# A change to a kernel

A Trainium2 kernel in raw Bass. Each change is traced through the code before it is run; then its result is given, and at the end why.

## The inputs

From the reference program:

~~~python
D_MODEL = 1024
BATCH = 1
SEQ = 256
DEPTH = 2
N_A_LAYERS = DEPTH // 2
N_B_LAYERS = DEPTH - N_A_LAYERS
DN_ALPHA = (2 * DEPTH) ** 0.25
DN_BETA = (8 * DEPTH) ** -0.25
LN_EPS = 1e-5
SSM_EXPAND = 2
SSM_D_INNER = SSM_EXPAND * D_MODEL
SSM_HEAD_DIM = 64
SSM_HEADS = SSM_D_INNER // SSM_HEAD_DIM
SSM_GROUPS = 4
SSM_STATE = 128
SSM_CONV = 4
SSM_CHUNK = 128
SSM_CONV_DIM = SSM_D_INNER + 2 * SSM_GROUPS * SSM_STATE
SSM_IN_DIM = SSM_D_INNER + SSM_CONV_DIM + SSM_HEADS
ATTN_HEAD_DIM = 64
ATTN_GROUPS = ((128, 1, 6), (512, 4, 5), (2048, 16, 5))
ATTN_HEADS = sum(g[2] for g in ATTN_GROUPS)
ATTN_WIDTH = ATTN_HEADS * ATTN_HEAD_DIM
ATTN_BLOCK = 128
N_BUCKETS = 32
MAX_DISTANCE = 2048
MOE_GROUPS = 4
MOE_EXPERTS_PER_GROUP = 8
MOE_TOP_K = 2
MOE_D_FF = 512
kernel_name = 'yoco_ssd_dilated_attn_hmoe'
~~~

The reference program's inputs, by name, type and shape:

~~~text
x: float32 [1, 256, 1024]
ssm_in_w: float32 [1, 1024, 5152]
ssm_conv_w: float32 [1, 4, 3072]
ssm_conv_b: float32 [1, 3072]
ssm_dt_bias: float32 [1, 32]
ssm_a_log: float32 [1, 32]
ssm_d: float32 [1, 32]
ssm_norm_w: float32 [1, 2048]
ssm_out_w: float32 [1, 2048, 1024]
kv_w: float32 [1024, 2048]
attn_q_w: float32 [1, 1024, 1024]
attn_o_w: float32 [1, 1024, 1024]
rel_bias: float32 [32, 16]
moe_group_w: float32 [2, 1024, 4]
moe_group_b: float32 [2, 4]
moe_expert_w: float32 [2, 4, 1024, 8]
moe_expert_b: float32 [2, 4, 8]
moe_gate_w: float32 [2, 4, 8, 1024, 512]
moe_up_w: float32 [2, 4, 8, 1024, 512]
moe_down_w: float32 [2, 4, 8, 512, 1024]
ln_g: float32 [2, 2, 1024]
ln_b: float32 [2, 2, 1024]
~~~

## The kernel

This version passes the check below. Parts that the changes do not touch are left out, as marked.

~~~python
import numpy as np
import concourse.bass as bass
from concourse import mybir
from contextlib import ExitStack
F32 = mybir.dt.float32
F32R = mybir.dt.float32r
ALU = mybir.AluOpType
ACT = mybir.ActivationFunctionType
AX = mybir.AxisListType
P = 128
D = 1024
S = 256
TB = S // P
KD = D // P
# ... lines 15 to 21 left out
E = 32
# ... lines 23 to 25 left out
NITEM = 44
assert CAND == P and NITEM >= E + (2 * S - E) // CAP + 5
RING = 6
SLOT = 4096
# ... lines 30 to 40 left out
C_ID, C_TRI, C_STRI, C_ONE, C_IOTA = 136, 264, 392, 520, 648
# ... lines 42 to 45 left out
C_LNB = C_LNG + 4 * KD
C_EXP = C_LNB + 4 * KD
C_THR = C_EXP + 1
C_K = C_THR + 1
C_END = C_K + 1
R_DTB, R_AL, R_DS, R_RB = 0, 32, 64, 96
R_END = R_RB + 2 * RC
def program(nc, x, xT, consts, rows, in_w, out_w, kv_w, q_w, o_w, bias_pack, gate_w, up_w, down_w,
            ln_g, ln_b, out):
    ctx = ExitStack()
    with ctx:
        def sem(name):
            return ctx.enter_context(nc.semaphore(name))
        arena_words = 28400
        with nc.sbuf_tensor("split_ring", [P, RING, SLOT], F32R) as split_ring:
            pass
        ring = ctx.enter_context(nc.sbuf_tensor("ring", [P, RING, SLOT], F32))
        with nc.sbuf_tensor("split_arena", [P, arena_words], F32R) as split_arena:
# ... lines 64 to 66 left out
        bank = [ctx.enter_context(nc.psum_tensor(f"bank{i}", [P, 512], F32)) for i in range(8)]
# ... lines 68 to 73 left out
        cst = take(C_END)
# ... lines 75 to 84 left out
        ones = cst[:, C_ONE:C_ONE + P]
# ... lines 86 to 121 left out
        hidT = take(512).rearrange("p (k c) -> p k c", k=4)
        selc = take(TB * P).rearrange("p (t c) -> p t c", t=TB)
        slot_gate = take(2)
# ... lines 125 to 134 left out
        tablesT = take(2 * TB * P)
        is_item = take(NITEM)
# ... lines 137 to 139 left out
        selT = split_arena[:, selT_at:selT_at + S]
        y_high = split_arena[:, yhigh_at:yhigh_at + D]
        y_low = split_arena[:, ylow_at:ylow_at + D]
# ... lines 143 to 148 left out
        v = take(TB * D).rearrange("p (t d) -> p t d", t=TB)
        osb = take(TB * D).rearrange("p (t d) -> p t d", t=TB)
# ... lines 151 to 162 left out
        small = ctx.enter_context(nc.sbuf_tensor("small", [P, 2, NITEM + 1], mybir.dt.int32))
        idx = ctx.enter_context(nc.sbuf_tensor("idx", [P, 32], mybir.dt.uint32))
        first = ctx.enter_context(nc.sbuf_tensor("first", [P, 2, 2], mybir.dt.int32))
        dec_flat = dec.rearrange("p c r i -> p (c r i)")
# ... lines 167 to 172 stand in the diff
        ln_in = sem("ln_in")
        dve_c, act_c, pool_c = sem("dve_c"), sem("act_c"), sem("pool_c")
        dt_mm, dt_a, dt_b, dt_c, dt_dve, acs_mm, dt_ready = (sem(n) for n in (
            "dt_mm", "dt_a", "dt_b", "dt_c", "dt_dve", "acs_mm", "dt_ready"))
        x_split = sem("x_split")
        w_high, w_low_p, w_low_v = sem("w_high"), sem("w_low_p"), sem("w_low_v")
        ch_mm, ch_seed, ch_conv, ch_silu = sem("ch_mm"), sem("ch_seed"), sem("ch_conv"), sem("ch_silu")
        cb_mm, cb_ready, btok_mm, btok_ready = sem("cb_mm"), sem("cb_ready"), sem("btok_mm"), sem("btok_ready")
        xt_mm, xt_ready = sem("xt_mm"), sem("xt_ready")
        dec_mm, dec_sub, dec_exp, dec_ready = sem("dec_mm"), sem("dec_sub"), sem("dec_exp"), sem("dec_ready")
        z_mm, z_ready, xw_ready, xd_ready = sem("z_mm"), sem("z_ready"), sem("xw_ready"), sem("xd_ready")
        st_mm, st_ready, yd_mm, yo_mm, y_gated, y_sq, y_ready = (sem(n) for n in (
            "st_mm", "st_ready", "yd_mm", "yo_mm", "y_gated", "y_sq", "y_ready"))
        yT_mm, yT_ready, yT_rest = sem("yT_mm"), sem("yT_ready"), sem("yT_rest")
        tb_mm, tb_row, tb_out, tb_in = sem("tb_mm"), sem("tb_row"), sem("tb_out"), sem("tb_in")
        var_ready, rstd_ready = sem("var_ready"), sem("rstd_ready")
        mix_mm = sem("mix_mm")
        h_ready = sem("h_ready")
        h_final = [sem(f"h_final{t}") for t in range(TB)]
        xn_ready = sem("xn_ready")
        hT_mm = sem("hT_mm")
        hT_a, hT_v = sem("hT_a"), sem("hT_v")
        aT_rest = sem("aT_rest")
        out_done = sem("out_done")
        att = {n: sem("att_" + n) for n in (
            "proj", "ev_a", "ev_v", "score", "negmax", "prob", "pt", "ptc", "pv", "oc",
# ... lines 199 to 208 stand in the diff
            n = [0]
            def link(ins):
                n[0] += 1
                ins.then_inc(s, 1)
                eng.wait_ge(s, n[0])
            return link
        def slab(w, i, k):
# ... lines 216 to 221 stand in the diff
        pre += [(J_Z + 2 * i, wide, slab(in_w, 6 + i, KD)) for i in range(4)]
        pre += [(J_OUT + 2 * i, tall, slab(out_w, i, 4)) for i in range(4)]
        mid = [(J_ATT + 2 * i, wide, slab(w, c, KD)) for i, (w, c) in enumerate((
            (kv_w, 0), (q_w, 0), (kv_w, 2), (kv_w, 3), (kv_w, 1), (q_w, 1)))]
        mid += [(J_ATT + 12 + 2 * i, tall, slab(o_w, i, 4)) for i in (0, 1)]
        def unit_buffer(u):
            kind, n = UNITS[u][:2]
            if kind == "V":
                return v[:, n % 2, (n // 2) * 512:(n // 2 + 1) * 512]
            return (kT if kind == "K" else qT)[:, n, :]
        def further_pairs(eng, L):
            return eng.value_load(small[0:1, L, NITEM:NITEM + 1], min_val=3, max_val=NITEM // 2 - 3)
        def first_two(eng, L):
            return [eng.value_load(first[0:1, L, i:i + 1], min_val=0, max_val=E - 1) for i in range(2)]
        def split_low(eng, unit, i, done):
            eng.wait_ge(w_high, i)
            unit.tensor_tensor(w_split[:, i % NSPLIT, 1], wide(J_IN + i // 4)[:, :, (i % 4) * P:(i % 4 + 1) * P],
                               w_split[:, i % NSPLIT, 0], ALU.subtract).then_inc(done, 1)
        @block.sync
        def _(sp):
            sp.dma_start(hT[:, :, :], xT).then_inc(x_in, 16)
            sp.dma_start(wide(0)[:, :, 0:P], slab(in_w, 0, KD)[:, :, 0:P]).then_inc(x_in, 16)
# ... lines 244 to 268 stand in the diff
                    load(j, shape, src)
                else:
                    sp.dma_start(wide(0)[:, :, P:512], slab(in_w, 0, KD)[:, :, P:512]).then_inc(w_full[0], 16)
                    sp.dma_start(cst[:, :], consts).then_inc(c_in, 16)
            pairs0 = load_moe(0, J_MOE0, 0)
            for j, shape, src in mid:
                load(j, shape, src, pairs0)
            load_moe(1, J_MOE1, pairs0)
            for t in range(TB):
                sp.wait_ge(h_final[t], 1)
                sp.dma_start(out[0, t * P:(t + 1) * P, :], h[:, t, :]).then_inc(out_done, 16)
            sp.wait_ge(out_done, 16 * TB)
        def filled(eng, j, pairs=None):
# ... lines 282 to 294 stand in the diff
            n = 16 * ((j + 1) // RING) + 4 * (c + 1)
            eng.wait_ge(w_full[(j + 1) % RING], n if pairs is None else pairs * 16 + n)
            here = slice(c * CH, (c + 1) * CH)
            unit.tensor_tensor(split_ring[:, j % RING, here], ring[:, j % RING, here],
                               split_ring[:, (j + 1) % RING, here], ALU.subtract).then_inc(done, 1)
        def high_low(j, k_tiles):
            return [split_ring[:, jj % RING, :].rearrange("p (k n) -> p k n", k=k_tiles) for jj in (j + 1, j)]
# ... lines 302 to 305 left out
        def token_transposes(pe, src, first_bank, done):
            for k in range(KD):
                for t in range(TB):
                    b = bank[first_bank + k // 2]
                    c = (k % 2) * S + t * P
                    last = nc.tensor.transpose(b[:, c:c + P], src[:, t, k * P:(k + 1) * P], ident)
# ... lines 312 to 314 left out
        def _(pe):
            mm = nc.tensor.matmul
            pe.wait_ge(x_in, 32)
            def channel_tile(i):
# ... lines 319 to 323 left out
                if i == 0:
                    for k in range(KD):
                        last = mm(bank[0][:, 0:S], wide(j)[:, k, 0:P], hT[:, k, :], start=k == 0, stop=k == KD - 1)
                else:
# ... lines 328 to 334 left out
                    for n, (w, a) in enumerate(((high, xT_high), (high, xT_low), (low, xT_high))):
                        for k in range(KD):
                            last = mm(bank[i % 2][:, 0:S], w[:, k, :], a[:, k, :], start=n == 0 and k == 0,
# ... lines 338 to 344 stand in the diff
                    pe.wait_ge(xt_ready, i - 1)
                for t in range(TB):
                    last = nc.tensor.transpose(bank[4 + i % 2][:, t * P:(t + 1) * P],
                                               xcm[:, i % 2, t * P:(t + 1) * P], ident)
                last.then_inc(xt_mm, 1)
            for i in range(8):
                channel_tile(i)
                if i == 1:
                    pe.wait_ge(c_in, 16)
                    for t in range(TB):
                        for k in range(KD):
                            last = mm(bank[6][:, t * NH:(t + 1) * NH], hT[:, k, t * P:(t + 1) * P],
                                      cst[:, C_DTW + k * NH:C_DTW + (k + 1) * NH], start=k == 0, stop=k == KD - 1)
                    last.then_inc(dt_mm, 1)
                    for L in range(2):
                        for k in range(KD):
                            c, b = C_RW + (L * KD + k) * RC, C_LNB + 2 * L * KD + k
                            mm(bank[7][:, 400 + L * RC:400 + (L + 1) * RC], cst[:, b:b + 1].to_broadcast([P, P]),
                               cst[:, c:c + RC], start=k == 0, stop=k == KD - 1)
                    pe.wait_ge(b_in, 16)
                    mm(bank[7][0:AH, 0:384], bp[:, 768:768 + AH], bp[:, 0:384], start=True,
# ... lines 366 to 368 left out
            for t in range(TB):
                mm(bank[7][:, t * NH:(t + 1) * NH], tri, dts[:, 2, t, :], start=True, stop=True)
            mm(bank[7][:, 64:64 + NH], ones, dts[:, 2, 0, :], start=True, stop=True).then_inc(acs_mm, 1)
# ... lines 372 to 397 left out
            def z_tile(g, t):
# ... lines 399 to 403 left out
                for k in range(KD):
                    if k % 2 == 0:
                        pe.wait_ge(piece_low, 4 * g + k // 2 + 1)
                    for n, (a, w) in enumerate(((xT_high, w_high_), (xT_low, w_high_), (xT_high, w_low_))):
                        mm(bank[2 + t][:, :], a[:, k, t * P:(t + 1) * P], w[:, k, :], start=k == 0 and n == 0,
# ... lines 409 to 414 left out
            for g in range(G):
# ... lines 416 to 419 left out
                for c in range(TB):
                    for r in range(HG):
                        b = bank[4 + 2 * c + r // 4]
                        a = dts[:, 2, c, g * HG + r:g * HG + r + 1]
                        last = mm(b[:, (r % 4) * P:(r % 4 + 1) * P], a.to_broadcast([P, P]), tri,
                                  start=True, stop=True)
                last.then_inc(dec_mm, 1)
                z_tile(g, 1)
# ... lines 428 to 434 stand in the diff
                if g:
                    y_transposes(g - 1, 6)
                pe.wait_ge(dec_ready, g + 1)
                for c in range(TB):
                    for r in range(HG):
                        last = mm(bank[c][:, r * HD:(r + 1) * HD], dec[:, c, r, :],
# ... lines 441 to 444 left out
                mm(bank[3][:, :], bcT[:, G + g, P:2 * P], stT[:, :], start=True, stop=True).then_inc(yo_mm, 1)
            pe.wait_ge(yT_rest, 12)
            def out_block(i, tiles, halves=(0, 1)):
# ... lines 448 to 452 left out
                for t in tiles:
                    for n, (a, w) in enumerate(((yT_high, w_high_), (yT_high, w_low_), (yT_low, w_high_))):
                        for c in halves:
                            last = mm(bank[4 + 2 * t + c][:, :], a[:, i, t * P:(t + 1) * P],
                                      w[:, i % 4, c * 512:(c + 1) * 512], start=i == 0 and n == 0,
                                      stop=i == 15 and n == 2, skip_group_check=True)
                return last
# ... lines 460 to 466 stand in the diff
            pe.wait_ge(yT_rest, 16)
            def last_blocks(t):
                for c in range(2):
# ... lines 470 to 474 left out
            def router_logits(L, t):
                first_bank = t_bank(2 * L) + 2 * t
                for half in range(2):
                    if t == 0:
                        pe.wait_ge(hT_a, 5 * L + half + 1)
                    else:
                        pe.wait_ge(hT_v if half else hT_a, 3 * L + 1 if half else 5 * L + 3)
                    for k in range(4 * half, 4 * half + 4):
                        c = C_RW + (L * KD + k) * RC
                        last = mm(bank[logit_bank(L)][:, t * RC:(t + 1) * RC], hT[:, k, t * P:(t + 1) * P], cst[:, c:c + RC],
                                  start=k == 0, stop=k == KD - 1)
                last.then_inc(moe[L]["logit"], 1)
# ... lines 487 to 490 left out
                    last = nc.tensor.transpose(b[:, (k % 4) * P:(k % 4 + 1) * P], h[:, t, k * P:(k + 1) * P], ident)
                    if k % 4 == 3:
                        last.then_inc(hT_mm, 1)
# ... lines 494 to 503 stand in the diff
            def normed():
                for t in range(TB):
                    pe.wait_ge(xn_ready, TB + t + 1)
# ... lines 507 to 511 left out
            def gather(m, half, wait):
                pe.wait_ge(m["sel"], wait)
                for k in range(4):
                    for t in range(TB):
                        d = (4 * half + k) * P
# ... lines 517 to 538 stand in the diff
                for t in range(TB):
                    nc.tensor.transpose(bank[7][:, t * P:(t + 1) * P], selc[:, t, :], ident)
                for t in range(TB):
                    last = mm(bank[7][:, S:S + 1], selg[:, t, :], ones[:, 0:1], start=t == 0, stop=t == TB - 1)
                last.then_inc(m["slot_turned"], 1)
                if following:
# ... lines 545 to 548 left out
                last.then_inc(m["hid_turned"], 1)
                if following:
                    gather(m, 1, q + 2)
                pe.wait_ge(m["hidT"], q + 1)
                def combine(c):
                    if c == 0:
                        pe.wait_ge(m["selT"], q + 1)
                    pe.wait_ge(m["y_high"], q * 2 + (c + 1))
                    pe.wait_ge(m["y_low"], q * 2 + (c + 1))
                    cc = slice(c * 512, (c + 1) * 512)
                    for t, _, b in COMBINE[2 * c:2 * c + 2]:
                        mm(bank[b][:, :], selT[:, t * P:(t + 1) * P], y_high[:, cc], start=True, stop=False)
                        mm(bank[b][:, :], selT[:, t * P:(t + 1) * P], y_low[:, cc], start=False,
                           stop=True).then_inc(m["comb"], 1)
                for c in range(2):
                    for k in range(4):
# ... lines 565 to 584 stand in the diff
                pe.wait_ge(m["mask"], L + 1)
                mask = rt[:, 0:TB * E].rearrange("p (t e) -> p t e", t=TB)
                b = bank[4]
                mm(b[:, 0:E], stri, mask[:, 0, :], start=True, stop=True)
                mm(b[:, E:2 * E], stri, mask[:, 1, :], start=True, stop=False)
                mm(b[:, E:2 * E], ones, mask[:, 0, :], start=False, stop=True)
                for i in range(NBLK):
                    for t in range(TB):
                        last = mm(b[i * E:(i + 1) * E, 2 * E:2 * E + 1], mask[:, t, :], ones[:, 0:1],
                                  start=t == 0, stop=t == TB - 1)
                last.then_inc(m["rank"], 1)
                pe.wait_ge(h_ready, L * 2 + 1)
                gather(m, 0, 1)
                pe.wait_ge(m["active"], L + 1)
                active = rt[:, 380:381]
                mm(bank[5][:, 0:1], stri, active, start=True, stop=True).then_inc(m["place"], 1)
                gather(m, 1, 1)
                pe.wait_ge(m["table"], L + 1)
                for a in range(2):
                    for t in range(TB):
# ... lines 605 to 623 stand in the diff
            turn_normed(0, 1)
            router_logits(0, 1)
            pairs0 = experts(0, J_MOE0, None)
            normed()
            def project(u):
                kind, n, j, first, last_use = UNITS[u]
# ... lines 630 to 632 left out
                for n3, (w, a) in enumerate(((w_high_, aT_high), (w_low_, aT_high), (w_high_, aT_low))):
                    if u == 0 and n3 == 2:
                        pe.wait_ge(aT_rest, 4)
                    for k in range(KD):
                        if first and n3 == 0 and k % 2 == 0:
# ... lines 638 to 641 left out
                        if kind == "V":
                            last = mm(bank[u % 2][:, :], a[:, k, (n % 2) * P:(n % 2 + 1) * P], w[:, k, :], **ends)
                        else:
# ... lines 645 to 651 stand in the diff
            def scores(n):
                projected(UNIT_OF_HEADS[n // 2])
                if n >= 2:
                    pe.wait_ge(att["prob"], n - 1)
                b, r, k = bank[4 + n % 2], HD * (n % 2), n // 2
                mm(b[:, 0:P], qT[r:r + HD, k, 0:P], kT[r:r + HD, k, 0:P], start=True, stop=True)
                mm(b[:, P:P + S], qT[r:r + HD, k, P:S], kT[r:r + HD, k, :], start=True,
# ... lines 659 to 667 left out
            def values(n):
# ... lines 669 to 673 left out
                mm(b[:, c:c + HD], pT[:, n % 2, 0:P], v[:, 0, n2:n2 + HD], start=True, stop=True)
                mm(b[:, c + HD:c + P], pT[:, n % 2, P:2 * P], v[:, 0, n2:n2 + HD], start=True, stop=False)
                mm(b[:, c + HD:c + P], pT[:, n % 2, 2 * P:3 * P], v[:, 1, n2:n2 + HD], start=False,
                   stop=True).then_inc(att["pv"], 1)
            for kind, n in ATT_ORDER:
                if kind == "project":
                    project(n)
                elif kind == "scores":
                    scores(n)
                elif kind == "turn":
# ... lines 684 to 689 left out
            def o_block(k, tiles, halves=(0, 1)):
# ... lines 691 to 696 left out
                for t in tiles:
                    for n, (a, w) in enumerate(((oT_high, w_high_), (oT_high, w_low_), (oT_low, w_high_))):
                        for c in halves:
                            last = mm(bank[2 * t + c][:, :], a[:, k, t * P:(t + 1) * P],
                                      w[:, k % 4, c * 512:(c + 1) * 512], start=k == 0 and n == 0,
                                      stop=k == KD - 1 and n == 2, skip_group_check=True)
# ... lines 703 to 715 stand in the diff
            router_logits(1, 1)
            experts(1, J_MOE1, pairs0)
        @block.gpsimd
        def _(pool):
# ... lines 720 to 730 left out
            for g in range(G):
                heads = slice(g * HG, (g + 1) * HG)
# ... lines 733 to 765 left out
            for n, st in enumerate((lnst, lnst, lnst2, lnst)):
                if n == 1:
                    pool.wait_ge(moe[0]["route"], 1)
# ... lines 769 to 790 left out
        def _(act):
# ... lines 792 to 815 left out
            def seed(i):
# ... lines 817 to 819 left out
                A(conv_acc[:, i % 2, :], bank[i % 2][:, 0:S], ACT.Identity, scale=cw(chan[i], 3),
                  bias=cst[:, C_CB + chan[i]:C_CB + chan[i] + 1]).then_inc(ch_seed, 1)
# ... lines 822 to 858 left out
            def yT_copy(g, first_bank):
                act.wait_ge(yT_mm, g + 1)
                for i in range(4 * g, 4 * g + 4):
                    A(yT_high[:, i, :], bank[first_bank + (i % 4) // 2][:, (i % 2) * S:(i % 2 + 1) * S], ACT.Copy,
                      scale=cst[:, C_NW + i:C_NW + i + 1]).then_inc(yT_ready, 1)
# ... lines 864 to 894 left out
            def copy_turned(L, t, half):
                act.wait_ge(hT_mm, 8 * L + 2 * t + half + 1)
                A(hT[:, 4 * half:4 * half + 4, t * P:(t + 1) * P],
                  bank[t_bank(2 * L) + 2 * t + half][:, :].rearrange("p (k s) -> p k s", k=4), ACT.Copy).then_inc(hT_a, 1)
            def copy_hT():
                for i in (0, 2):
                    act.wait_ge(hT_mm, 4 + i + 1)
                    for k in (2 * i, 2 * i + 1):
                        g, b = C_LNG + KD + k, C_LNB + KD + k
                        A(hT[:, k, :], bank[4 + i][:, (k % 2) * S:(k % 2 + 1) * S], ACT.Identity,
                          scale=cst[:, g:g + 1], bias=cst[:, b:b + 1])
                        last = A(aT_high[:, k, :], bank[4 + i][:, (k % 2) * S:(k % 2 + 1) * S], ACT.Identity,
                                 scale=cst[:, g:g + 1], bias=cst[:, b:b + 1])
                    last.then_inc(hT_a, 1)
            def copy_exT(m, n):
                act.wait_ge(m["gathered"], n * 2 - 1)
# ... lines 911 to 917 stand in the diff
                act.wait_ge(m["slot_gate"], q + 1)
                act.wait_ge(m["added"], q * 4 + 1)
                A(selT, bank[7][:, 0:S], ACT.Copy).then_inc(m["selT"], 1)
                if following:
                    copy_exT(m, q + 2)
                for c in range(2):
# ... lines 924 to 933 stand in the diff
                    for chunk in (2, 3):
                        high_chunk(act, J_ATT, chunk, q + 1)
            def experts(L, base, before):
                m = moe[L]
                act.wait_ge(m["gsub"], L + 1)
                ge = rt[:, 64:72]
                A(ge, ge, ACT.Exp).then_inc(m["gexp"], 1)
                act.wait_ge(m["dsub"], L + 1)
                A(rt[:, 72:74], rt[:, 72:74], ACT.Exp).then_inc(m["dexp"], 1)
                copy_exT(m, 1)
                act.wait_ge(m["turned"], L + 1)
                A(tablesT, bank[6][:, :], ACT.Copy).then_inc(m["turnedc"], 1)
                act.wait_ge(h_ready, L * 2 + 1)
                A(yacc[:, :, :], h[:, :, :], ACT.Copy, scale=ALPHA).then_inc(m["added"], 1)
                act.wait_ge(m["route"], L + 1)
                further = further_pairs(act, L)
                with act.Fori(0, further) as q:
                    expert_pair(m, base, q, before, True)
                expert_pair(m, base, further, before, False)
                return further + 1
# ... lines 954 to 957 left out
            pairs0 = experts(0, J_MOE0, None)
# ... lines 959 to 1013 left out
        def _(dve):
# ... lines 1015 to 1039 left out
            def likely_experts(L):
# ... lines 1041 to 1059 left out
                V.tensor_copy(first[:, L, :], at[:, 0:2]).then_inc(moe[L]["first"], 1)
# ... lines 1061 to 1176 left out
            def copy_hT():
                for i in (1, 3):
                    dve.wait_ge(hT_mm, 4 + i + 1)
                    for k in (2 * i, 2 * i + 1):
                        g, b = C_LNG + KD + k, C_LNB + KD + k
                        last = V.tensor_scalar(hT[:, k, :], bank[4 + i][:, (k % 2) * S:(k % 2 + 1) * S],
                                               cst[:, g:g + 1], cst[:, b:b + 1], ALU.mult, ALU.add)
                    link(last)
                    V.tensor_copy(aT_high[:, 2 * i:2 * i + 2, :], hT[:, 2 * i:2 * i + 2, :]).then_inc(hT_v, 1)
                for i in range(4):
# ... lines 1187 to 1190 left out
                    two = slice(2 * i, 2 * i + 2)
# ... lines 1192 to 1195 left out
            def of_pair(table, q):
                return table[:, :, bass.ds(q * 2, 2)].unsqueeze(3).to_broadcast([P, TB, 2, CAP])
# ... lines 1198 to 1206 left out
            def copy_exT(m, n):
                dve.wait_ge(m["gathered"], n * 2)
                V.tensor_copy(exT[:, 4:8, :], bank[1][:, :].rearrange("p (k c) -> p k c", k=4)
# ... lines 1210 to 1216 stand in the diff
                dve.wait_ge(m["hid_turned"], q + 1)
                V.tensor_copy(hidT.rearrange("p k c -> p (k c)"), bank[4][:, :]).then_inc(m["hidT"], 1)
                if following:
                    copy_exT(m, q + 2)
                    select_slots(m, q + 1)
                    select(m, of_pair(rank_item, q + 2))
                def rest(c):
                    cc = slice(c * 512, (c + 1) * 512)
                    dve.wait_ge(m["y_high"], q * 2 + (c + 1))
                    V.scalar_tensor_tensor(y_low[:, cc], bank[5 + c][:, :], slot_gate[:, 0:1], y_high[:, cc],
                                           ALU.mult, ALU.subtract).then_inc(m["y_low"], 1)
                def add(i):
                    t, c, b = COMBINE[i]
                    dve.wait_ge(m["comb"], q * 4 + (i + 1))
                    a = yacc[:, t, c * 512:(c + 1) * 512]
                    V.tensor_tensor(a, a, bank[b][:, :], ALU.add).then_inc(m["added"], 1)
                if following:
                    rest(0)
                    rest(1)
                    for i in range(4):
                        add(i)
                    return
                rest(0)
                add(0)
                add(1)
                dve.wait_ge(m["added"], q * 4 + 3)
                column_sums(lnst, yacc, 0, 0)
                rest(1)
                column_sums(lnst, yacc, 1, 0)
                for t in range(TB):
                    add(2 + t)
                    dve.wait_ge(m["added"], q * 4 + (4 + t))
                    column_sums(lnst, yacc, t, 1)
                    variance(lnst, t)
            def experts(L, base, before):
# ... lines 1252 to 1271 left out
                dve.wait_ge(m["first"], L + 1)
                guess = first_two(dve, L)
# ... lines 1274 to 1302 left out
                for i, e in enumerate(guess):
                    ins = T(sel[:, :, i * CAP:(i + 1) * CAP], iota.unsqueeze(1).to_broadcast([P, TB, CAP]),
                            gt[:, :, bass.ds(e, 1)].to_broadcast([P, TB, CAP]), ALU.is_equal)
                ins.then_inc(m["sel"], 1)
                active = rt[:, 380:381]
                T(active, bank[4][:, 2 * E:2 * E + 1], threshold[:, L:L + 1], ALU.is_gt).then_inc(m["active"], 1)
                for b in range(NBLK):
                    V.tensor_scalar(tables[:, 0, :, b * E:(b + 1) * E], gt, -1.0 * CAP * b, None, ALU.add)
# ... lines 1311 to 1320 left out
                for b in range(NBLK):
                    ins = T(tables[:, 1, :, b * E:(b + 1) * E].rearrange("p t (g e) -> p t g e", g=G),
# ... lines 1323 to 1328 left out
                T(is_item, iota[:, 0:NITEM], cnt[:, 1:2].to_broadcast([P, NITEM]), ALU.is_equal).then_inc(m["item"], 1)
                copy_exT(m, 1)
                dve.wait_ge(m["listed"], L + 1)
                link(V.tensor_copy(small[0:1, L, 0:NITEM], bank[5][0:1, 64:64 + NITEM]))
                taken = bank[5][0:1, 130:128 + NITEM].rearrange("p (i two) -> p i two", two=2)
                link(V.tensor_reduce(cnt[0:1, 5:6], taken[:, :, 0], AX.X, ALU.add))
# ... lines 1335 to 1340 stand in the diff
                further = further_pairs(dve, L)
                select_slots(m, 0)
                select(m, of_pair(rank_item, 1))
                with dve.Fori(0, further) as q:
                    expert_pair(m, base, q, before, True)
                expert_pair(m, base, further, before, False)
                return further + 1
# ... lines 1348 to 1350 left out
            pairs0 = experts(0, J_MOE0, None)
# ... lines 1352 to 1418 left out
UNITS = [("K", i, J_ATT, i == 0, i == 3) for i in range(4)]
# ... lines 1420 to 1454 left out
def kernel(**inputs):
# ... lines 1456 to 1459 left out
    ca = np.ascontiguousarray
    lay = lambda w: w.reshape(KD, P, -1).transpose(1, 0, 2).reshape(P, -1)
    def by_columns(w):
        return ca(w.reshape(KD, P, -1, 512).transpose(2, 1, 0, 3)).reshape(-1, P, SLOT)
    def by_rows(w):
        return ca(w.reshape(-1, 4, P, D).transpose(0, 2, 1, 3)).reshape(-1, P, SLOT)
# ... lines 1466 to 1472 stand in the diff
    consts = np.concatenate([
        a["ssm_conv_w"][0].reshape(4, 24, P).transpose(2, 1, 0).reshape(P, 96),
        a["ssm_conv_b"][0].reshape(24, P).T,
        a["ssm_norm_w"][0].reshape(16, P).T,
        np.eye(P, dtype=f), (k[:, None] <= k[None]).astype(f), (k[:, None] < k[None]).astype(f),
        np.ones((P, P), f), np.broadcast_to(np.arange(1, CAP + 1, dtype=f), (P, CAP)),
        lay(router[0]), lay(router[1]), lay(a["ssm_in_w"][0][:, 5120:5152]),
        a["ln_g"].reshape(4 * KD, P).T, a["ln_b"].reshape(4 * KD, P).T,
        (k % E).astype(f)[:, None], (k // E * CAP + 0.5).astype(f)[:, None], k.astype(f)[:, None]], 1)
    rows = np.concatenate([a["ssm_dt_bias"][0], a["ssm_a_log"][0], a["ssm_d"][0]]
                          + [b for i in range(2) for b in (a["moe_group_b"][i], np.full(4, -3.0e38, f),
                                                             a["moe_expert_b"][i].reshape(-1))])
# ... lines 1485 to 1489 left out
    arrays = {
        "x": ca(a["x"]), "xT": ca(a["x"][0].T.reshape(KD, P, S).transpose(1, 0, 2)),
        "consts": ca(consts), "rows": ca(rows), "in_w": in_blocks, "out_w": by_rows(a["ssm_out_w"][0]),
        "kv_w": by_columns(a["kv_w"]), "q_w": by_columns(a["attn_q_w"][0]), "o_w": by_rows(a["attn_o_w"][0]),
        "bias_pack": bias_pack,
        "gate_w": expert_in(a["moe_gate_w"]), "up_w": expert_in(a["moe_up_w"]),
        "down_w": expert_out(a["moe_down_w"]), "ln_g": ca(a["ln_g"]), "ln_b": ca(a["ln_b"]),
    }
    nc = bacc.Bacc("TRN2", target_bir_lowering=False, num_devices=1)
    args = [nc.dram_tensor("in_" + n, v.shape, F32, kind="ExternalInput").ap() for n, v in arrays.items()]
    args.append(nc.dram_tensor("out_0", (1, S, D), F32, kind="ExternalOutput").ap())
# ... lines 1501 to 1503 left out
~~~

## The check

Each version is built for the chip and then run in the instruction-level simulator with its race detector on. The run must end, and the outputs must be finite and agree with the reference within bounds. A version can fail by a data race, a semaphore race, a deadlock, NaN or inf, wrong values, a read of memory that it has not written, or a refusal by the build. The simulator fills memory that was never written with NaN and refuses most reads of bytes that still belong to an earlier tile.

## Change 1, to the kernel above

~~~diff
--- before.py
+++ after.py
@@ -167,6 +167,7 @@
         bp = dec_flat[0:32, 0:384 * 2 + AH]
         trow = dec_flat[0:AH, 1024:1024 + 384]
         w_full = [sem(f"w_full{i}") for i in range(RING)]
+        w_second = [sem(f"w_second{i}") for i in range(RING)]
         piece_low = sem("piece_low")
         w_used = sem("w_used")
         x_in, c_in, r_in, h_in, b_in = (sem(n) for n in ("x_in", "c_in", "r_in", "h_in", "b_in"))
@@ -199,10 +200,10 @@
             "ln", "lse", "wexp", "o", "oT", "oTa", "oTl")}
         routing = {n: sem("route_" + n) for n in (
             "first", "logit", "gsub", "gexp", "dsub", "dexp", "mask", "rank", "active", "place", "table", "turned",
-            "turnedc", "item", "listed", "route")}
+            "turnedc", "item", "listed", "ranked", "route")}
         moe = [routing | {n: sem(f"moe{L}_" + n) for n in (
             "sel", "gathered", "exT_a", "exT_v", "silu", "hid", "slot_sel", "slot_turned",
-            "slot_gate", "selT", "hid_turned", "hidT", "down_first", "y_high", "y_low", "comb", "added",
+            "slot_gate", "selT", "hid_turned", "hidT", "y_high", "y_low", "comb", "added",
             "end")} for L in range(2)]
         block = ctx.enter_context(nc.Block())
         def in_order(eng, s):
@@ -216,6 +217,8 @@
             return w[i].rearrange("p (k n) -> p k n", k=k)
         def wide(j):
             return ring[:, j % RING, :].rearrange("p (k n) -> p k n", k=KD)
+        def by_columns_down(j):
+            return ring[:, j % RING, :].rearrange("p (c k n) -> p c k n", c=2, k=4)
         def tall(j):
             return ring[:, j % RING, :].rearrange("p (k n) -> p k n", k=4)
         pre = [(J_IN + i, wide, slab(in_w, i, KD)) for i in range(6)]
@@ -244,25 +247,39 @@
             def load(j, shape, src, pairs=None):
                 if j >= RING:
                     n = j - RING + 1
-                    sp.wait_ge(w_used, n if pairs is None else pairs * 6 + n)
+                    sp.wait_ge(w_used, 2 * n if pairs is None else pairs * 12 + (2 * n + 1))
                 sp.dma_start(shape(j), src).then_inc(w_full[j % RING], 16)
-            def load_pair(L, base, q, experts):
-                for i, (w, shape) in enumerate(((gate_w, wide), (gate_w, wide), (up_w, wide), (up_w, wide),
-                                                (down_w, tall), (down_w, tall))):
-                    j = base + i
-                    sp.wait_ge(w_used, q * 6 + (j - RING + 1))
-                    k = 4 if shape is tall else KD
-                    src = w[L, bass.ds(experts[i % 2], 1)].rearrange("e p (k n) -> p (e k) n", k=k)
-                    sp.dma_start(shape(j), src).then_inc(w_full[j % RING], 16)
+            def load_kind(L, base, q, experts, kind, halves=False, first=False):
+                w = (gate_w, up_w, down_w)[kind]
+                for half in range(2 if halves else 1):
+                    here = slice(half * SLOT // 2, (half + 1) * SLOT // 2) if halves else slice(0, SLOT)
+                    for e in range(2):
+                        j = base + 2 * kind + e
+                        last_half = half if halves else 1
+                        free = 2 * (2 * kind + e + 1) if first else 4 * kind + 2 * last_half + e + 1
+                        sp.wait_ge(w_used, q * 12 + (2 * (base - RING) + free))
+                        src = w[L, bass.ds(experts[e], 1), :, here].rearrange("e p x -> p (e x)")
+                        sp.dma_start(ring[:, j % RING, here], src).then_inc((w_second if half else w_full)[j % RING], 16)
             def load_moe(L, base, before):
                 sp.wait_ge(moe[L]["first"], L + 1)
-                load_pair(L, base, before, first_two(sp, L))
+                guess = first_two(sp, L)
+                for kind in range(3):
+                    load_kind(L, base, before, guess, kind, first=True)
                 sp.wait_ge(moe[L]["route"], L + 1)
                 further = further_pairs(sp, L)
-                with sp.Fori(0, further) as p:
-                    e = [sp.value_load(small[0:1, L, bass.ds(p * 2 + 2 + i, 1)], min_val=0, max_val=E - 1)
-                         for i in range(2)]
-                    load_pair(L, base, p + (before + 1), e)
+                def experts(p):
+                    return [sp.value_load(small[0:1, L, bass.ds(p * 2 + 2 + i, 1)], min_val=0, max_val=E - 1)
+                            for i in range(2)]
+                second = experts(0)
+                for kind in range(3):
+                    load_kind(L, base, before + 1, second, kind, halves=kind < 2)
+                with sp.Fori(1, further - 1) as p:
+                    e = experts(p)
+                    for kind in range(3):
+                        load_kind(L, base, p + (before + 1), e, kind)
+                last = experts(further - 1)
+                for kind in range(3):
+                    load_kind(L, base, further + before, last, kind, halves=kind == 2)
                 return further + (before + 1)
             for j, shape, src in pre:
                 if j:
@@ -282,13 +299,13 @@
             n = 16 * (j // RING + 1)
             eng.wait_ge(w_full[j % RING], n if pairs is None else pairs * 16 + n)
         def consumed(eng, base, q, before, n):
-            eng.wait_ge(w_used, (q if before is None else before + q) * 6 + (base + n))
+            eng.wait_ge(w_used, (q if before is None else before + q) * 12 + (2 * base + n))
         CH = SLOT // 4
         def high_chunk(act, j, c, pairs=None):
             if c == 0:
                 filled(act, j, pairs)
                 n = j + 1 - RING + 1
-                act.wait_ge(w_used, n if pairs is None else pairs * 6 + n)
+                act.wait_ge(w_used, 2 * n if pairs is None else pairs * 12 + 2 * n)
             nc.scalar.activation(split_ring[:, (j + 1) % RING, c * CH:(c + 1) * CH],
                                  ring[:, j % RING, c * CH:(c + 1) * CH], ACT.Copy).then_inc(w_full[(j + 1) % RING], 4)
         def low_chunk(eng, unit, done, j, c, pairs=None):
@@ -338,7 +355,7 @@
                                       stop=n == 2 and k == KD - 1)
                 last.then_inc(ch_mm, 1)
                 if i % 4 == 3:
-                    pe.drain().then_inc(w_used, 1)
+                    pe.drain().then_inc(w_used, 2)
             def xs_transpose(i):
                 pe.wait_ge(ch_silu, 8 + i + 1)
                 if i >= 2:
@@ -428,7 +445,7 @@
                 if g:
                     z_tile(g, 0)
                 pe.drain().then_inc(z_mm, 1)
-                pe.drain().then_inc(w_used, 2)
+                pe.drain().then_inc(w_used, 4)
                 pe.wait_ge(xw_ready, g + 1)
                 pe.wait_ge(dec_sub, g + 1)
                 mm(bank[4][:, :], btok[:, g, :], xw[:, :], start=True, stop=True).then_inc(st_mm, 1)
@@ -460,7 +477,7 @@
             for i in range(8):
                 out_block(i, range(TB))
                 if i % 4 == 3:
-                    pe.drain().then_inc(w_used, 2)
+                    pe.drain().then_inc(w_used, 4)
             y_transposes(3, 0)
             for i in range(8, 12):
                 out_block(i, (0,))
@@ -494,10 +511,10 @@
             last_blocks(0)
             for i in range(8, 12):
                 last = out_block(i, (1,))
-            last.then_inc(w_used, 2)
+            last.then_inc(w_used, 4)
             turn_normed(0, 0)
             last_blocks(1)
-            pe.drain().then_inc(w_used, 2)
+            pe.drain().then_inc(w_used, 4)
             def keep_clock(n, b):
                 for _ in range(n):
                     mm(bank[b][:, :], ident, cst[:, C_RW:C_RW + 512], start=True, stop=True)
@@ -517,22 +534,30 @@
                         last = mm(bank[half][:, k * P:(k + 1) * P], h[:, t, d:d + P], sel[:, t, :],
                                   start=t == 0, stop=t == TB - 1)
                 last.then_inc(m["gathered"], 1)
-            def expert_in(base, q, before, first, out_bank):
+            def expert_in(base, q, before, first, out_bank, halves, between=None):
                 for k in range(KD):
+                    if between:
+                        between(k)
                     for e in range(2):
                         if k == 0:
                             filled(pe, base + first + e, q if before is None else before + q)
+                        if k == KD // 2 and halves:
+                            pe.wait_ge(w_second[(base + first + e) % RING], 16 if before is None else 32)
                         last = mm(bank[out_bank][64 * e:64 * e + 64, :], exT[:, k, 64 * e:64 * e + 64],
                                   wide(base + first + e)[:, k, :], start=k == 0, stop=k == KD - 1)
-                        if k == KD - 1:
+                        if k % 4 == 3:
                             last.then_inc(w_used, 1)
-            def gate(L, base, q, before):
+            def gate(L, base, q, before, halves=False, between=None):
+                def second_rows(k):
+                    if between:
+                        between(k)
+                    if k == KD // 2:
+                        pe.wait_ge(moe[L]["exT_v"], q + 1)
                 pe.wait_ge(moe[L]["exT_a"], q + 1)
-                pe.wait_ge(moe[L]["exT_v"], q + 1)
-                expert_in(base, q, before, 0, 2)
-            def up(L, base, q, before):
-                expert_in(base, q, before, 2, 3)
-            def expert_pair(L, base, q, before, following):
+                expert_in(base, q, before, 0, 2, halves, second_rows)
+            def up(L, base, q, before, halves=False):
+                expert_in(base, q, before, 2, 3, halves)
+            def expert_pair(L, base, q, before, following, halves=False):
                 m = moe[L]
                 pe.wait_ge(m["slot_sel"], q + 1)
                 pe.wait_ge(m["added"], q * 4 + 1)
@@ -565,20 +590,20 @@
                         for e in range(2):
                             if k == 0 and c == 0:
                                 filled(pe, base + 4 + e, q if before is None else before + q)
+                            elif k == 0 and not following:
+                                pe.wait_ge(w_second[(base + 4 + e) % RING], 16 if before is None else 32)
                             last = mm(bank[5 + c][64 * e:64 * e + 64, :], hidT[:, k, 64 * e:64 * e + 64],
-                                      tall(base + 4 + e)[:, k, c * 512:(c + 1) * 512], start=k == 0, stop=k == 3)
-                            if k == 3 and c == 1:
+                                      by_columns_down(base + 4 + e)[:, c, k, :], start=k == 0, stop=k == 3)
+                            if k == 3:
                                 last.then_inc(w_used, 1)
                         if c and k == 1 and not following:
                             combine(0)
-                    if c == 0:
-                        last.then_inc(m["down_first"], 1)
                 if following:
-                    gate(L, base, q + 1, before)
+                    gate(L, base, q + 1, before, halves)
                     combine(0)
                 combine(1)
                 if following:
-                    up(L, base, q + 1, before)
+                    up(L, base, q + 1, before, halves)
             def experts(L, base, before):
                 m = moe[L]
                 keep_clock(3, 6)
@@ -605,19 +630,24 @@
                         c = (a * TB + t) * P
                         last = nc.tensor.transpose(bank[6][:, c:c + P], tables[:, a, t, :], ident)
                 last.then_inc(m["turned"], 1)
-                pe.wait_ge(m["item"], L + 1)
-                mm(bank[5][0:1, 64:64 + NITEM], cst[:, C_EXP:C_EXP + 1], is_item, start=True, stop=True)
-                mm(bank[5][0:1, 128:128 + NITEM], ones[:, 0:1], is_item, start=True, stop=True)
-                pe.wait_ge(m["turnedc"], L + 1)
-                for i in range(2 * TB):
-                    last = mm(bank[7][:, i * NITEM:(i + 1) * NITEM], tablesT[:, i * P:(i + 1) * P], is_item,
-                              start=True, stop=True)
-                last.then_inc(m["listed"], 1)
-                gate(L, base, 0, before)
+                def lists(k):
+                    if k == 2:
+                        pe.wait_ge(m["item"], L + 1)
+                        mm(bank[5][0:1, 64:64 + NITEM], cst[:, C_EXP:C_EXP + 1], is_item, start=True, stop=True)
+                        mm(bank[5][0:1, 128:128 + NITEM], ones[:, 0:1], is_item, start=True,
+                           stop=True).then_inc(m["listed"], 1)
+                    if k == 4:
+                        pe.wait_ge(m["turnedc"], L + 1)
+                        for i in range(2 * TB):
+                            last = mm(bank[7][:, i * NITEM:(i + 1) * NITEM], tablesT[:, i * P:(i + 1) * P], is_item,
+                                      start=True, stop=True)
+                        last.then_inc(m["ranked"], 1)
+                gate(L, base, 0, before, between=lists)
                 up(L, base, 0, before)
                 pe.wait_ge(m["route"], L + 1)
                 further = further_pairs(pe, L)
-                with pe.Fori(0, further) as q:
+                expert_pair(L, base, 0, before, True, True)
+                with pe.Fori(1, further) as q:
                     expert_pair(L, base, q, before, True)
                 expert_pair(L, base, further, before, False)
                 return further + 1
@@ -645,7 +675,7 @@
                             last = mm(bank[u % 2][:, 0:S], w[:, k, (n % 4) * P:(n % 4 + 1) * P], a[:, k, :], **ends)
                 last.then_inc(att["proj"], 1)
                 if last_use:
-                    pe.drain().then_inc(w_used, 2)
+                    pe.drain().then_inc(w_used, 4)
             def projected(u):
                 pe.wait_ge(att["ev_a"], u // 2 + 1)
                 pe.wait_ge(att["ev_v"], (u + 1) // 2)
@@ -703,13 +733,13 @@
                 return last
             for k in range(4):
                 o_block(k, range(TB))
-            pe.drain().then_inc(w_used, 2)
+            pe.drain().then_inc(w_used, 4)
             for t in range(TB):
                 for c in range(2):
                     for k in range(4, KD):
                         last = o_block(k, (t,), (c,))
                     last.then_inc(mix_mm, 1)
-            pe.drain().then_inc(w_used, 2)
+            pe.drain().then_inc(w_used, 4)
             turn_normed(1, 0)
             router_logits(1, 0)
             turn_normed(1, 1)
@@ -911,7 +941,7 @@
                 A(exT[:, 0:4, :], bank[0][:, :].rearrange("p (k c) -> p k c", k=4),
                   ACT.Copy).then_inc(m["exT_a"], 1)
             def expert_pair(m, base, q, before, following):
-                consumed(act, base, q, before, 2)
+                consumed(act, base, q, before, 4)
                 act.wait_ge(m["hid"], q + 1)
                 A(silu_g[:, :], bank[2][:, :], ACT.Silu).then_inc(m["silu"], 1)
                 split_next = not following and base == J_MOE0
@@ -924,10 +954,7 @@
                     if c == 1 and split_next:
                         for chunk in (0, 1):
                             high_chunk(act, J_ATT, chunk, q + 1)
-                    if c == 0:
-                        act.wait_ge(m["down_first"], q + 1)
-                    else:
-                        consumed(act, base, q, before, 6)
+                    consumed(act, base, q, before, 10 + 2 * c)
                     A(y_high[:, c * 512:(c + 1) * 512], bank[5 + c][:, :], ACT.Copy,
                       scale=slot_gate[:, 0:1]).then_inc(m["y_high"], 1)
                 if split_next:
@@ -1210,7 +1237,7 @@
                               ).then_inc(m["exT_v"], 1)
             def expert_pair(m, base, q, before, following):
                 dve.wait_ge(m["silu"], q + 1)
-                consumed(dve, base, q, before, 4)
+                consumed(dve, base, q, before, 8)
                 V.tensor_tensor(hid[:, :], silu_g[:, :], bank[3][:, :], ALU.mult).then_inc(m["hid"], 1)
                 dve.wait_ge(m["slot_turned"], q + 1)
                 V.tensor_copy(slot_gate[:, 0:1], bank[7][:, S:S + 1]).then_inc(m["slot_gate"], 1)
@@ -1335,6 +1362,7 @@
                 link(V.tensor_copy(small[0:1, L, NITEM:NITEM + 1], cnt[0:1, 5:6]))
                 V.tensor_copy(cnt[:, 6:7], cnt[:, 0:1]).then_inc(m["route"], 1)
                 n = TB * NITEM
+                dve.wait_ge(m["ranked"], L + 1)
                 link(V.tensor_copy(rank_item.rearrange("p t i -> p (t i)"), bank[7][:, 0:n]))
                 link(V.tensor_copy(gate_item.rearrange("p t i -> p (t i)"), bank[7][:, n:2 * n]))
                 dve.wait_ge(m["route"], L + 1)
@@ -1466,7 +1494,7 @@
     in_cols = [4096, 4608, 2048, 2560, 3072, 3584, 0, 512, 1024, 1536]
     in_blocks = by_columns(np.concatenate([a["ssm_in_w"][0][:, c:c + 512] for c in in_cols], 1))
     expert_in = lambda w: ca(w.reshape(2 * E, KD, P, 512).transpose(0, 2, 1, 3)).reshape(2, E, P, SLOT)
-    expert_out = lambda w: ca(w.reshape(2 * E, 4, P, D).transpose(0, 2, 1, 3)).reshape(2, E, P, SLOT)
+    expert_out = lambda w: ca(w.reshape(2 * E, 4, P, 2, 512).transpose(0, 2, 3, 1, 4)).reshape(2, E, P, SLOT)
     k = np.arange(P)
     router = [np.concatenate([a["moe_group_w"][i], np.zeros((D, 4), f),
                               a["moe_expert_w"][i].transpose(1, 0, 2).reshape(D, E)], 1) for i in range(2)]
~~~

### Trace

1. Hunks in order.
 - New `w_second[6]`. `routing` gains `ranked`. `moe` loses `down_first`.
 - `by_columns_down` view added.
 - `load` waits `2*n`, or `pairs*12 + (2*n+1)`. `load_pair` becomes `load_kind` with halves. `load_moe` peels the second and last rounds.
 - `consumed` and `high_chunk` rescaled to 12 per round.
 - PE `w_used` drains double.
 - `expert_in` increments at `k % 4 == 3`, waits `w_second` at k=4 when halved, and takes `between`. `gate` waits `exT_v` at k=4.
 - Down reads column-major slabs and increments per column half.
 - The `lists` matmuls move inside the first gate. PE peels pair 0.
 - ACT and DVE thresholds change to 4, 8, 10, 12. DVE waits `ranked`. The host `expert_out` is transposed.

2. Slot numbering. `pre` runs 6 slabs, then 4 pairs, then 4 pairs: 22 indices. The formula of the passing code, `pairs*6 + (j-RING+1)`, must be reachable for J_ATT, and total old consumption was base + 6*pairs. J_ATT = J_MOE0 = 22 fits; J_ATT = 28 would ask for 23 above 6*pairs when only 22 exist. With the 16 attention indices, J_MOE1 = 38. The definitions are left out, but these values fit every printed formula.

3. Does doubling stay consistent? Channel slabs: `pe.drain().then_inc(w_used, 2)` six times = 12. z: 4*4 = 16, total 28. Out: 4+4+4+4 = 16, total 44 = 2*22. Attention: six `last_use` slabs and two o slabs, 8*4 = 32, total 12*pairs + 76 = 12*pairs + 2*38. Both MoE bases match `2 * base`.

4. Expert round counts, relative to its start: gate e0/e1 at k=3 give 1, 2; at k=7 give 3, 4; up gives 5 to 8; down c=0 gives 9, 10 and c=1 gives 11, 12. ACT's `consumed(... 4)` covers both experts' gates before the read of bank 2; DVE's 8 covers up in bank 3; ACT's `10 + 2 * c` gives 10 and 12 for banks 5 and 6. Every increment comes from PE, whose matmuls complete in program order according to the Trainium skill's TensorE page, so no value can be met by a different mixture.

5. Can `load_kind` overwrite live weights? Round 1 of layer 0 waits 12 + 2*16 + free = 44 + free. Gate half 0, e0: free 1, so k 0 to 3 of e0 have been read. Half 1: free 3 and 4. Up: 5, 6, 7, 8. Unhalved down: 11, 12. First-round loads wait 32 + 2 through 32 + 12 = 44, all prior out slabs. A half of 2048 words is exactly k 0 to 3 for `wide`, and exactly c=0 for `by_columns_down`. For the last round, down halves wait 9, 10 then 11, 12 of the preceding round. No overlap is left.

6. Loop trips. With further = 3: `second` is round 1; `Fori(1, 2)` gives p=1, round 2; `last` uses experts(2) and count index 3 + before, round 3. PE does pair 0, pairs 1 and 2, then pair 3. With further = 19, the largest expert index read is 18*2 + 3 = 39, inside 45 entries. Pair 0 calls gate(1) and up(1) with halves=True, matching the halved second load; the last pair alone waits `w_second` for down, matching `halves=kind == 2`.

7. Are 16 and 32 the right `w_second` values? Layer 0 slots: gate 4,5, up 0,1, down 2,3: each of the six gets exactly one second-half DMA. Layer 1, base 38: 2,3,4,5,0,1, each once again. PE waits 16, then 32. A layer 1 increment is issued behind `w_used` values that follow PE's layer 0 waits, so DMAs sharing a semaphore are never in flight together. `w_full` still gains 16 per round, and the full reload of a halved slot sits behind count 3 or 4, after the `w_second` wait.

8. The odd `+1` in `load`. J_ATT, n=17: 12*pairs + 35; the last round starts at 12*pairs + 32, so this is gate e0 fully read (3). J_ATT+2: 39, up e0 at 7. J_ATT+4: 43, down e0 at 11. J_ATT+6, n=23: 47; PE reaches 48 once the first attention slab is finished. J_ATT+12, n=29: 59, reached at 60. `high_chunk` on J_ATT waits 36, gate e1 at 4. No deadlock, no early overwrite.

9. Moved lists. At k=2 PE waits `item`; DVE raises it before `copy_exT(m, 1)`, which needs `gathered` 2, already issued. At k=4 PE waits `turnedc`, which needs only `turned`, then `exT_v`. DVE's `exT_v` increment precedes its `listed` wait. SP issues all six first loads before waiting on `route`, so gate weights do not depend on `listed`. No cycle.

10. Does DVE read bank 7 early? `listed` now covers bank 5 only, and the reads of bank 7 follow `dve.wait_ge(m["ranked"], L + 1)`. While PE writes bank 7, DVE reads bank 5: different banks. PE's later overwrite of bank 7 in pair 0 waits `slot_sel`, raised after DVE's copies. `route` can now precede the bank 7 products. ACT's first writes after it wait count 4, later than `lists`; SP's expert loads write only the ring. Pool also waits `route`; its following lines are left out.

11. Late `exT_v`: `copy_exT` on DVE fills `exT[:, 4:8, :]` and ACT fills 0:4, so k 0 to 3 need only `exT_a`. PE still waits `exT_v` before any later gather into bank 1. Bank 2's former reader: down(q) waited `hidT`, which follows `hid` and so `silu`. In round 0 the `hT_a`/`hT_v` and `h_ready` waits stand earlier on PE.

12. Removed `down_first`: its one waiter is gone and count 10 replaces it. PE's last-pair `combine(0)` waits `y_high`, available after 10, while PE is already at c=1, k=1: no cycle.

13. Host layout: (k, P, c, 512) transposed to (P, c, k, 512), read as `[:, c, k, :]`. Values agree. The DMA source groups a size-one `e` with `x`, as the old `(e k)` did with k. Net semaphores: plus 6, plus 1, minus 2; the printed names come to roughly 150, under the 256 on the core, of which some are reserved. `gate` and `expert_in` argument orders agree.

14. Nothing found fails on the printed lines. The riskiest new access is the half-slab DMA into a slot whose other half is being read; `sp.wait_ge(w_used, ... + free)` with disjoint `here` closes it on one side, and `pe.wait_ge(w_second[...])` on the other. Residual risk is Pool's hidden work after `route` and the unseen J constants. The forecast is a pass.

Verdict before the run: it passes the check (chance of passing: 85 in 100).

### Result

The version passed the check. It also gave the right result on a Trainium2 chip.

## Why change 1 passed

A near version deadlocked:

~~~text
DeadlockException: Deadlock detected!
simulate(): machine quiescent with 41 timeline(s) still parked — deadlock:
  core 0 I-2260: parked on SemWait { wait: SyncWait { sync_type: semaphore, id: 217, ant_name: Some("moe0_hid"), wait_mode: sem_ge_imm, wait_value: Some(2), wait_reg: None }, receive_overhead_ns: 29 }
  core 0 I-4110: parked on SemWait { wait: SyncWait { sync_type: semaphore, id: 105, ant_name: Some("w_full5"), wait_mode: sem_ge_reg, wait_value: None, wait_reg: Some("Pool_tmp_4107") }, receive_overhead_ns: 35 }
[cut]
~~~

From that version to this one:

~~~diff
--- before.py
+++ after.py
@@ -478,5 +478,5 @@
                 out_block(i, range(TB))
                 if i % 4 == 3:
-                    pe.drain().then_inc(w_used, 2)
+                    pe.drain().then_inc(w_used, 4)
             y_transposes(3, 0)
             for i in range(8, 12):
@@ -512,8 +512,8 @@
             for i in range(8, 12):
                 last = out_block(i, (1,))
-            last.then_inc(w_used, 2)
+            last.then_inc(w_used, 4)
             turn_normed(0, 0)
             last_blocks(1)
-            pe.drain().then_inc(w_used, 2)
+            pe.drain().then_inc(w_used, 4)
             def keep_clock(n, b):
                 for _ in range(n):
~~~

The change counts two units of `w_used` per ring slab, so every PE increment before the experts must double along with the waits. The place most easily missed is the output projection. With each output-projection increment at 4, the channel tiles give 6*2 = 12, the z blocks 4*4 = 16 and the output blocks 4*4 = 16. The total is 44, which is `2 * base` for J_MOE0 = 22, a value inferred from the printed formulas.

The near version kept 2 in the two loop drains, in `last.then_inc(w_used, 2)` and in the drain after `last_blocks(1)`. Its total is 36. The first expert loads want 34 to 44. They still proceed, because gate and up each add 4, but PE then stops at 44. ACT's `consumed(act, base, q, before, 4)` wants 48, so no expert Silu runs and DVE makes no `hid` for the pair.

The message shows a wait on `moe0_hid` at 2, likely PE's in the first pair. ACT's own `act.wait_ge(m["hid"], q + 1)` before Silu implies an earlier increment, in lines left out. The parked wait on `w_full5` is likely Pool waiting for the split of the first attention slab, since (22 + 1) % 6 = 5. The rule, that the base term of a `consumed` threshold must equal the sum of the increments made before that phase, comes from the code.

The trace in hindsight. Step 3 decided it: its sum 12 + 16 + 16 = 44 includes exactly the four increments that the near version left at 2.

Step 7 is false in "the full reload of a halved slot sits behind count 3 or 4". That holds for gate slots; up slots reload behind 7 or 8, and the halved down slots behind 11 or 12. The conclusion survives.

Step 2 inferred the J constants. Steps 10 and 11 leaned on left-out lines for `select_slots`, Pool and PE's hidden waits. Step 14 left Pool's work after `route` and those constants open. The pass settles both for the tested run, and the chip gave the right result as well.

To carry over. When a change rescales the unit of a shared counting semaphore, sum every increment of each earlier phase and compare the total with the base term in the later waits, because a shortfall can let the first loads through and park a later consumer.
